# A change to a kernel

A Trainium2 kernel in Tile for eight cores. Each change is traced through the code before it is run; then its result is given, and at the end why.

## The inputs

From the reference program:

~~~python
D_MODEL = 1024
BATCH = 1
SEQ = 1024
DEPTH = 1
D_SSM = 1024
D_ATTN = 1024
D_MIX = D_SSM + D_ATTN
SSM_HEAD_DIM = 64
SSM_HEADS = D_SSM // SSM_HEAD_DIM
SSM_GROUPS = 2
SSM_HPG = SSM_HEADS // SSM_GROUPS
D_STATE = 128
D_CONV = 5
CHUNK = 128
CONV_CH = D_SSM + 2 * SSM_GROUPS * D_STATE
ATTN_HEAD_DIM = 64
ATTN_HEADS = D_ATTN // ATTN_HEAD_DIM
KV_HEADS = 4
Q_PER_KV = ATTN_HEADS // KV_HEADS
WINDOW = 128
BLK = 128
NUM_BUCKETS = 32
MAX_DISTANCE = 128
MAX_EXACT = 8
EPS = 1e-6
NEG_INF = -1e30
PROJ_SIZES = [
    D_SSM,
    CONV_CH,
    2 * SSM_HEADS,
    ATTN_HEADS * ATTN_HEAD_DIM,
    KV_HEADS * ATTN_HEAD_DIM,
    KV_HEADS * ATTN_HEAD_DIM,
    D_ATTN,
]
D_PROJ = int(sum(PROJ_SIZES))
PROJ_SPLITS = [int(s) for s in np.cumsum(PROJ_SIZES)[:-1]]
kernel_name = "hymba_ssd_swa_bidir_layer"
_drawn_inputs = setup_float32
def setup_float32(seed: int = 0) -> dict:
    key = jax.random.key(0)
    ks = jax.random.split(key, 16)
    f32 = jnp.float32
    x = jax.random.normal(ks[0], (BATCH, SEQ, D_MODEL), f32)
    norm_in_g = 1.0 + 0.02 * jax.random.normal(ks[1], (D_MODEL,), f32)
    w_in = jax.random.normal(ks[2], (D_MODEL, D_PROJ), f32) * D_MODEL ** -0.5
    conv_w = jax.random.normal(ks[3], (D_CONV, CONV_CH), f32) * D_CONV ** -0.5
    conv_b = 0.02 * jax.random.normal(ks[4], (CONV_CH,), f32)
    dt0 = jnp.exp(jax.random.uniform(ks[5], (2, SSM_HEADS), f32,
                                     math.log(1e-3), math.log(1e-1)))
    dt_bias = dt0 + jnp.log(-jnp.expm1(-dt0))
    a_log = jnp.log(jax.random.uniform(ks[6], (2, SSM_HEADS), f32, 1.0, 16.0))
    d_skip = 1.0 + 0.1 * jax.random.normal(ks[7], (SSM_HEADS,), f32)
    ssd_norm_g = 1.0 + 0.02 * jax.random.normal(ks[8], (D_SSM,), f32)
    rel_bias = 0.1 * jax.random.normal(ks[9], (NUM_BUCKETS, ATTN_HEADS), f32)
    sink = 0.5 * jax.random.normal(ks[10], (ATTN_HEADS,), f32)
    attn_norm_g = 1.0 + 0.02 * jax.random.normal(ks[11], (D_ATTN,), f32)
    w_out = jax.random.normal(ks[12], (DEPTH, D_MIX, D_MODEL), f32) * D_MIX ** -0.5
    final_norm_g = 1.0 + 0.02 * jax.random.normal(ks[13], (D_MODEL,), f32)
    return {"x": x, "norm_in_g": norm_in_g, "w_in": w_in, "conv_w": conv_w,
            "conv_b": conv_b, "dt_bias": dt_bias, "a_log": a_log, "d_skip": d_skip,
            "ssd_norm_g": ssd_norm_g, "rel_bias": rel_bias, "sink": sink,
            "attn_norm_g": attn_norm_g, "w_out": w_out, "final_norm_g": final_norm_g}
def setup_float32(seed=0):
    import zlib
    import numpy as np
    out = dict(_drawn_inputs(seed))
    spreads = {}
    factors = {'conv_b': 3.514,
     'ssd_norm_g': 6.181,
     'sink': 8.0,
     'attn_norm_g': 5.653,
     'final_norm_g': 2.738}
    for name, (base, spread) in spreads.items():
        noise = np.random.default_rng([zlib.crc32(name.encode()), seed]).standard_normal(out[name].shape)
        drawn = base * np.exp(spread * noise) if base else spread * noise
        out[name] = __import__('jax').numpy.asarray(drawn.astype(out[name].dtype))
    for name, factor in factors.items():
        out[name] = (out[name] * factor).astype(out[name].dtype)
    return out
def setup_inputs():
    return {k: jnp.asarray(v).astype(jnp.bfloat16) for k, v in setup_float32(0).items()}
~~~

## The kernel

This version passes the check below. Lines that stand in the diff are not repeated here, as marked.

~~~python
import math
import numpy as np
import ml_dtypes
from concourse import mybir
import concourse.bass as bass
BF = mybir.dt.bfloat16
F32 = mybir.dt.float32
# ... lines 8 to 13 stand in the diff
def dump(name, ap):
    if _dbg is not None:
        _dbg(name, ap)
def input_shard_spec():
    return {}
def _consts():
    t = np.arange(128)
    eye = np.eye(128)
    ule = (t[:, None] <= t[None, :]).astype(np.float32)
    uge = (t[:, None] >= t[None, :]).astype(np.float32)
    sgt = (t[:, None] > t[None, :]).astype(np.float32)
    slt = (t[:, None] < t[None, :]).astype(np.float32)
    ones = np.ones((128, 128), np.float32)
    j = np.arange(512)
    rel = j - 255
    half = 16
    n = np.abs(rel)
    nf = np.maximum(n, 1).astype(np.float32)
    large = 8 + (np.log(nf / np.float32(8)) / np.float32(math.log(16.0)) * np.float32(8)).astype(np.int32)
    large = np.minimum(large, half - 1)
    bucket = (rel > 0).astype(np.int32) * half + np.where(n < 8, n, large)
    oh = np.zeros((128, 512), np.float32)
    inw = n <= 128
    oh[bucket[inw], j[inw]] = 1.0
    oh[32, ~inw] = -1e30
    return np.concatenate([eye, ule, uge, sgt, slt, ones, eye[::-1], oh], axis=1).astype(ml_dtypes.bfloat16)
def _edges():
    e = np.zeros((8, 4), np.float32)
    e[0, 0] = -1e30
    e[7, 1] = -1e30
    e[:, 2] = 1.0
    e[:, 3] = 1.0
    e[0, 2] = 0.0
    e[7, 3] = 0.0
    return e
def kernel(tc, ins, outs):
    nc = tc.nc
    out = outs[0]
    V, S, P, T = nc.vector, nc.scalar, nc.gpsimd, nc.tensor
    cst_d = nc.inline_tensor(_consts(), name="cst_tab")
    edge_d = nc.inline_tensor(_edges(), name="edge_tab")
    vd = nc.dram_tensor("vd_scratch", [16, 512], BF)
# ... lines 56 to 63 stand in the diff
        def st(shape, dt, name):
            return sb.tile(shape, dt, name=name, tag=SHARE.get(name, name))
        def pa(name, shape=(128, 512), dt=F32):
            return ps.tile(list(shape), dt, name=name, tag="A", bufs=6)
        def pt(name, shape=(128, 1024), dt=BF):
            return ps.tile(list(shape), dt, name=name, tag="T", bufs=2)
        flip = [0]
        def evac(out_ap, in_ap, eng=None):
            if eng is None:
                eng = "VS"[flip[0] % 2]
                flip[0] += 1
            if eng == "V":
# ... lines 76 to 83 stand in the diff
        SGT = cst[:, 384:512]
# ... lines 85 to 208 stand in the diff
        S.activation(lu[:], eu[:], ACT.Ln, bias=ONE32)
        dt = st([128, 32], F32, "dt")
# ... lines 211 to 264 stand in the diff
        Xf = st([128, 16, 64], BF, "Xf")
        Xb = st([128, 16, 64], BF, "Xb")
        V.tensor_tensor(out=Xf[:], in0=xs3, in1=bch(dt[:, 0:16]), op=ALU.mult)
# ... lines 268 to 348 stand in the diff
                    T.matmul(qp[:, j * 128:(j + 1) * 128], Wq[hf][:, k, j * 128:(j + 1) * 128], hT[:, k, OWN], start=(k == 0), stop=(k == 7))
            qv = qp[:].rearrange("p (a m s) -> p a m s", a=2, m=2)
            for e in range(2):
                for aa in range(2):
                    o_ = qT[aa * 64:(aa + 1) * 64, hf * 4:(hf + 1) * 4, :].rearrange("p (m e) s -> p e m s", e=2)[:, e]
                    i_ = qv[e * 64:(e + 1) * 64, aa]
                    if e == aa:
# ... lines 356 to 412 stand in the diff
        rs_ = st([128, 2], F32, "rs_")
        r2v = rcv2[:].rearrange("p c (d f) -> p c d f", d=2)
        for g in range(2):
            tmp = []
            for di in range(2):
                yo = pa("yo")
                T.matmul(yo[:].rearrange("p (c f) -> p c f", c=4), bc[:, 2 + g, :], r2v[:, g * 4:(g + 1) * 4, di, :], start=True, stop=True)
                tt = st([128, 8, 64], F32, f"yt{g}{di}")
                V.tensor_tensor(out=tt[:], in0=yo[:].rearrange("p (h d) -> p h d", h=8),
# ... lines 422 to 444 stand in the diff
                    T.matmul(oacc[i][:], yT[:, k, :], wt[:, k % 4, i * 512:(i + 1) * 512], start=False, stop=(which == 0 and k == 7))
        fs = st([128, 2], F32, "fs")
        for i in range(2):
            S.activation(junk[:, i * 512:(i + 1) * 512], oacc[i][:], ACT.Square, accum_out=fs[:, i:i + 1])
        fr = st([128, 1], F32, "fr")
        P.tensor_tensor(out=fr[:], in0=fs[:, 0:1], in1=fs[:, 1:2], op=ALU.add)
        rstd_of(fr[:], fr[:], 1024.0)
        mine = st([128, 1024], BF, "mine")
        for i in range(2):
            V.scalar_tensor_tensor(out=mine[:, i * 512:(i + 1) * 512], in0=oacc[i][:], scalar=fr[:], in1=gfin[:, i * 512:(i + 1) * 512],
                                   op0=ALU.mult, op1=ALU.mult)
        every = st([128, 8, 1024], BF, "every")
        with tc.collective(replica_groups=GROUPS, shared_outs=[every[:]], sems=1) as cc:
            (recv,) = cc.sems
            inc = cc.remote_dma_broadcast_einops(every[:], mine[:], remote_sem=recv, repeat="R p f -> S p R f")
            cc.wait_inc(recv, inc, acquire=[every[:]])
        nc.sync.dma_start(out=out[0].rearrange("(r p) f -> p r f", p=128), in_=every[:])
~~~

## The check

Each version is built for the chip and then run in the instruction-level simulator with its race detector on. The run must end, and the outputs must be finite and agree with the reference within bounds. A version can fail by a data race, a semaphore race, a deadlock, NaN or inf, wrong values, a read of memory that it has not written, or a refusal by the build. The simulator fills memory that was never written with NaN and refuses most reads of bytes that still belong to an earlier tile. Tile gives a tile its slot at its first write; tiles of one tag take their slots in the order in which the code first writes them, while other ready work may be reordered; a deadlock over slots is found when the kernel is built.

## Change 1, to the kernel above

~~~diff
--- before.py
+++ after.py
@@ -8,6 +8,7 @@
 ACT = mybir.ActivationFunctionType
 ALU = mybir.AluOpType
 AX = mybir.AxisListType
+ET = mybir.EngineType
 GROUPS = [list(range(8))]
 EPS = 1e-6
 _dbg = None
@@ -56,8 +57,8 @@
     x = ins["x"]
     w_in = ins["w_in"]
     w_out = ins["w_out"]
-    pid = nc.sync.partition_id()
-    with tc.sbuf_pool(name="sb", bufs=1) as sb, tc.psum_pool(name="ps", bufs=1) as ps:
+    with tc.sbuf_pool(name="sb", bufs=1) as sb, tc.psum_pool(name="ps", bufs=1) as ps, \
+            tc.manual_schedule(engines={ET.PE, ET.DVE, ET.Activation, ET.Pool, ET.SP}):
         SHARE = {"every": "dg", "Wo0": "Wbc", "Wo1": "Wxs0", "Wo2": "Wxs1", "Wo3": "Wkv", "Sf": "af", "Sb": "ab",
                  "yt00": "Xf", "yt01": "Xb", "yt10": "Xfd", "yt11": "Xbd", "snd2": "snd", "yd": "E", "oat": "x0",
                  "ya": "x2", "zs": "gin", "mine": "xn1", "xn0": "xn1", "xn2": "xs", "gas": "xsD"}
@@ -76,8 +77,31 @@
                 V.tensor_copy(out=out_ap, in_=in_ap)
             else:
                 S.activation(out_ap, in_ap, ACT.Copy)
-        cst = st([128, 1408], BF, "cst")
-        nc.scalar.dma_start(out=cst[:], in_=cst_d[:, :])
+        def after(inst, dep, why):
+            tc.add_manual_dep(inst.ins, dep.ins.name,
+                              mybir.DependencyInfo(mybir.DependencyClass.Sync, mybir.DependencyReason.DATA), reason=why)
+        cst = st([128, 896], BF, "cst")
+        nc.sync.dma_start(out=cst[:], in_=cst_d[:, 0:896])
+        oht = st([33, 512], BF, "oht")
+        rb = st([33, 16], BF, "rb")
+        cwr = st([6, 1536], BF, "cwr")
+        cbr = st([1, 1024], BF, "cbr")
+        gro = st([1, 1024], BF, "gro")
+        gsm = st([16, 128], BF, "gsm")
+        small = st([128, 96], BF, "small")
+        P.memset(rb[:], 1.0)
+        nc.scalar.dma_start(out=cwr[0:5, :], in_=ins["conv_w"][:, :])
+        nc.scalar.dma_start(out=cwr[5:6, :], in_=ins["conv_b"][:].unsqueeze(0))
+        nc.scalar.dma_start(out=gro[:], in_=ins["norm_in_g"][:].unsqueeze(0))
+        nc.scalar.dma_start(out=small[:, 32:64], in_=ins["a_log"][:, :].flatten().partition_broadcast(128))
+        pid = nc.sync.partition_id()
+        offs = [((pid + 7) & 7) * 128, pid * 128, ((pid + 1) & 7) * 128]
+        X = {}
+        for b in (1, 0, 2):
+            X[b] = st([128, 1024], BF, f"x{b}")
+            nc.sync.dma_start(out=X[b][:], in_=x[0, bass.ds(offs[b], 128), :])
+        edge = st([128, 4], F32, "edge")
+        nc.sync.dma_start(out=edge[:], in_=edge_d[bass.ds(pid, 1), :].squeeze(0).partition_broadcast(128))
         I = cst[:, 0:128]
         ULE = cst[:, 128:256]
         UGE = cst[:, 256:384]
@@ -85,124 +109,167 @@
         SLT = cst[:, 512:640]
         ONES = cst[:, 640:768]
         FLIP = cst[:, 768:896]
-        OH = cst[0:33, 896:1408]
-        rb = st([33, 16], BF, "rb")
-        P.memset(rb[:], 1.0)
-        nc.scalar.dma_start(out=rb[0:32, :], in_=ins["rel_bias"][:, :])
-        cwr = st([6, 1536], BF, "cwr")
-        nc.scalar.dma_start(out=cwr[0:5, :], in_=ins["conv_w"][:, :])
-        nc.scalar.dma_start(out=cwr[5:6, :], in_=ins["conv_b"].unsqueeze(0) if hasattr(ins["conv_b"], "unsqueeze") else ins["conv_b"][:].unsqueeze(0))
-        cbr = st([1, 1024], BF, "cbr")
-        nc.scalar.dma_start(out=cbr[:], in_=ins["conv_b"][0:1024].unsqueeze(0))
-        gin = st([128, 1024], BF, "gin")
-        nc.scalar.dma_start(out=gin[:], in_=ins["norm_in_g"][:].partition_broadcast(128))
-        xb = []
-        offs = [((pid + 7) & 7) * 128, pid * 128, ((pid + 1) & 7) * 128]
-        for b in (1, 0, 2):
-            xt = st([128, 1024], BF, f"x{b}")
-            nc.sync.dma_start(out=xt[:], in_=x[0, bass.ds(offs[b], 128), :])
-            xb.append((b, xt))
-        x_own = xb[0][1]
-        edge = st([128, 4], F32, "edge")
-        nc.sync.dma_start(out=edge[:], in_=edge_d[bass.ds(pid, 1), :].squeeze(0).partition_broadcast(128))
+        chain = []
+        def big(eng, **kw):
+            d = eng.dma_start(**kw)
+            if len(chain) >= 3:
+                after(d, chain[-3], "load window")
+            chain.append(d)
+            return d
         def wload(name, c0, n):
             t = st([128, 8, n], BF, name)
-            nc.sync.dma_start(out=t[:], in_=w_in[:, c0:c0 + n].rearrange("(k p) c -> p k c", p=128))
+            for hh in range(2):
+                big(nc.sync, out=t[:, hh * 4:(hh + 1) * 4, :],
+                    in_=w_in[hh * 512:(hh + 1) * 512, c0:c0 + n].rearrange("(k p) c -> p k c", p=128))
             return t
         Wbc = wload("Wbc", 2048, 544)
-        Wxs = [wload(f"Wxs{i}", 1024 + 512 * i, 512) for i in range(2)]
-        gsm = st([16, 128], BF, "gsm")
-        nc.scalar.dma_start(out=gsm[0:8, :], in_=ins["ssd_norm_g"][:].rearrange("(k p) -> k p", p=128))
-        nc.scalar.dma_start(out=gsm[8:16, :], in_=ins["attn_norm_g"][:].rearrange("(k p) -> k p", p=128))
-        small = st([128, 96], BF, "small")
+        nc.scalar.dma_start(out=cbr[:], in_=ins["conv_b"][0:1024].unsqueeze(0))
         nc.scalar.dma_start(out=small[:, 0:32], in_=ins["dt_bias"][:, :].flatten().partition_broadcast(128))
-        nc.scalar.dma_start(out=small[:, 32:64], in_=ins["a_log"][:, :].flatten().partition_broadcast(128))
         nc.scalar.dma_start(out=small[:, 64:80], in_=ins["d_skip"][:].partition_broadcast(128))
         nc.scalar.dma_start(out=small[:, 80:96], in_=ins["sink"][:].partition_broadcast(128))
+        nc.scalar.dma_start(out=oht[:], in_=cst_d[0:33, 896:1408])
+        nc.scalar.dma_start(out=rb[0:32, :], in_=ins["rel_bias"][:, :])
+        Wxs = [wload(f"Wxs{i}", 1024 + 512 * i, 512) for i in range(2)]
         Wkv = wload("Wkv", 3616, 512)
         Wq = [wload(f"Wq{i}", 2592 + 512 * i, 512) for i in range(2)]
         biasT = st([128, 16, 384], BF, "biasT")
-        vps = pa("vps", (16, 512))
-        T.matmul(vps[:], rb[:], OH, start=True, stop=True)
-        vsb = st([16, 512], BF, "vsb")
-        V.tensor_copy(out=vsb[:], in_=vps[:])
-        nc.scalar.dma_start(out=vd[:, :], in_=vsb[:])
-        vtoe = bass.AP(vd, 0, [[1, 128], [512, 16], [1, 384]])
-        nc.scalar.dma_start(out=biasT[:], in_=vtoe)
-        Wz = [wload(f"Wz{i}", 512 * i, 512) for i in range(2)]
-        Wga = [wload(f"Wga{i}", 4128 + 512 * i, 512) for i in range(2)]
-        Wo = []
-        for i in range(4):
-            t = st([128, 4, 1024], BF, f"Wo{i}")
-            r0 = ((i + 2) % 4) * 512
-            nc.sync.dma_start(out=t[:], in_=w_out[0, r0:r0 + 512, :].rearrange("(k p) c -> p k c", p=128))
-            Wo.append(t)
-        gfin = st([128, 1024], BF, "gfin")
-        nc.scalar.dma_start(out=gfin[:], in_=ins["final_norm_g"][:].partition_broadcast(128))
         cst32 = st([128, 4], F32, "cst32")
         P.memset(cst32[:, 0:1], -0.5)
         P.memset(cst32[:, 1:2], 1.0)
+        kpad = st([128, 4, 384], BF, "kpad")
+        P.memset(kpad[:], 0.0)
         NHALF = cst32[:, 0:1]
         ONE32 = cst32[:, 1:2]
         def rstd_of(dst, ss, n):
             P.tensor_scalar(out=dst, in0=ss, scalar1=1.0 / n, scalar2=EPS, op0=ALU.mult, op1=ALU.add)
             P.tensor_tensor(out=dst, in0=dst, in1=NHALF.to_broadcast(list(dst.shape)), op=ALU.pow)
-        hT = st([128, 8, 384], BF, "hT")
-        junk = st([128, 1024], BF, "junk")
-        for b, xt in xb:
-            ss = st([128, 1], F32, f"ss{b}")
-            S.activation(junk[:], xt[:], ACT.Square, accum_out=ss[:])
-            r = st([128, 1], F32, f"rs{b}")
-            rstd_of(r[:], ss[:], 1024.0)
-            if b != 1:
-                r2 = st([128, 1], F32, f"rse{b}")
-                P.tensor_tensor(out=r2[:], in0=r[:], in1=edge[:, 2 + b // 2:3 + b // 2], op=ALU.mult)
-                r = r2
-            xn = st([128, 1024], BF, f"xn{b}")
-            V.scalar_tensor_tensor(out=xn[:], in0=xt[:], scalar=r[:], in1=gin[:], op0=ALU.mult, op1=ALU.mult)
-            tp = pt(f"tpx{b}")
-            for k in range(8):
-                T.transpose(tp[:, k * 128:(k + 1) * 128], xn[:, k * 128:(k + 1) * 128], I)
-            tpv = tp[:].rearrange("p (k s) -> p k s", k=8)
-            evac(hT[:, 0:4, b * 128:(b + 1) * 128], tpv[:, 0:4, :], "V")
-            evac(hT[:, 4:8, b * 128:(b + 1) * 128], tpv[:, 4:8, :], "S")
+        gin = st([128, 1024], BF, "gin")
+        for i in range(2):
+            gb = pa("gb")
+            T.matmul(gb[:], ONES[0:1, :], gro[:, i * 512:(i + 1) * 512], start=True, stop=True)
+            evac(gin[:, i * 512:(i + 1) * 512], gb[:], "SV"[i])
         cps = pa("cps", (128, 72))
         for t in range(12):
             T.matmul(cps[:, t * 6:(t + 1) * 6], cwr[:, t * 128:(t + 1) * 128], cst[0:6, 0:6], start=True, stop=True)
         cw = st([128, 12, 6], F32, "cw")
         V.tensor_copy(out=cw[:].rearrange("p a b -> p (a b)"), in_=cps[:])
-        gps = pa("gps", (128, 16))
-        T.matmul(gps[:], gsm[:], cst[0:16, 0:16], start=True, stop=True)
-        gcol = st([128, 16], F32, "gcol")
-        V.tensor_copy(out=gcol[:], in_=gps[:])
         dg = st([128, 12, 5, 128], BF, "dg")
-        order = [8, 9, 10, 11, 0, 1, 2, 3, 4, 5, 6, 7]
-        for n, t in enumerate(order):
+        def diag(t, eng):
+            if eng == "P":
+                P.tensor_tensor(out=dg[:, t, :, :], in0=I.unsqueeze(1).to_broadcast([128, 5, 128]),
+                                in1=cw[:, t, 0:5].unsqueeze(2).to_broadcast([128, 5, 128]), op=ALU.mult)
+                return
             for k in range(5):
-                eng = P if (n * 5 + k) % 4 == 3 else V
-                eng.tensor_scalar(out=dg[:, t, k, :], in0=I, scalar1=cw[:, t, k:k + 1], scalar2=None, op0=ALU.mult)
+                if eng == "V":
+                    V.tensor_scalar(out=dg[:, t, k, :], in0=I, scalar1=cw[:, t, k:k + 1], scalar2=None, op0=ALU.mult)
+                else:
+                    S.activation(dg[:, t, k, :], I, ACT.Copy, scale=cw[:, t, k:k + 1])
+        hT = st([128, 8, 384], BF, "hT")
+        junk = st([128, 1024], BF, "junk")
+        ssq, rsx = {}, {}
+        for b in (1, 0, 2):
+            ssq[b] = st([128, 1], F32, f"ss{b}")
+            S.activation(junk[:], X[b][:], ACT.Square, accum_out=ssq[b][:])
+            rsx[b] = st([128, 1], F32, f"rs{b}")
+            rstd_of(rsx[b][:], ssq[b][:], 1024.0)
+            if b != 1:
+                P.tensor_tensor(out=rsx[b][:], in0=rsx[b][:], in1=edge[:, 2 + b // 2:3 + b // 2], op=ALU.mult)
+            if b == 1:
+                diag(10, "P")
+            elif b == 0:
+                diag(11, "P")
         negA = st([128, 32], F32, "negA")
-        S.activation(negA[:], small[:, 32:64], ACT.Exp)
+        xg = {}
+        xg[1] = st([128, 1024], BF, "xn1")
+        V.tensor_tensor(out=xg[1][:], in0=X[1][:], in1=gin[:], op=ALU.mult)
+        diag(8, "V")
+        for b in (1, 0, 2):
+            if b != 1:
+                xg[b] = st([128, 1024], BF, f"xn{b}")
+                V.tensor_tensor(out=xg[b][:], in0=X[b][:], in1=gin[:], op=ALU.mult)
+            V.tensor_scalar(out=xg[b][:], in0=xg[b][:], scalar1=rsx[b][:], scalar2=None, op0=ALU.mult)
+            tp = pt(f"tpx{b}")
+            for k in range(8):
+                T.transpose(tp[:, k * 128:(k + 1) * 128], xg[b][:, k * 128:(k + 1) * 128], I)
+            tpv = tp[:].rearrange("p (k s) -> p k s", k=8)
+            evac(hT[:, 0:4, b * 128:(b + 1) * 128], tpv[:, 0:4, :], "V")
+            evac(hT[:, 4:8, b * 128:(b + 1) * 128], tpv[:, 4:8, :], "S")
+            if b == 1:
+                diag(9, "V")
         OWN = slice(128, 256)
         HAL = slice(126, 258)
         xpre = st([128, 12, 132], BF, "xpre")
-        def proj_pre(tiles, wt, c0):
+        def proj_pre(tiles, wt, c0, eng):
             pp = pa("pp_pre", (128, 3 * 132))
             n = len(tiles)
             for i, t in enumerate(tiles):
                 for k in range(8):
                     T.matmul(pp[:, i * 132:(i + 1) * 132], wt[:, k, c0 + i * 128:c0 + (i + 1) * 128], hT[:, k, HAL],
                              start=(k == 0), stop=(k == 7))
-            evac(xpre[:, tiles[0]:tiles[0] + n, :].rearrange("p a b -> p (a b)"), pp[:, 0:n * 132])
-        proj_pre([8, 9], Wbc, 0)
-        proj_pre([10, 11], Wbc, 256)
+            evac(xpre[:, tiles[0]:tiles[0] + n, :].rearrange("p a b -> p (a b)"), pp[:, 0:n * 132], eng)
+        bc = st([128, 4, 128], BF, "bc")
+        def conv_bc(i):
+            pc = pa("pc", (128, 128))
+            for k in range(5):
+                T.matmul(pc[:], dg[:, 8 + i, k, :], xpre[:, 8 + i, k:k + 128], start=(k == 0), stop=(k == 4))
+            S.activation(bc[:, i, :], pc[:], ACT.Silu, bias=cw[:, 8 + i, 5:6])
+        xs = st([128, 1024], BF, "xs")
+        def conv_xs(hf):
+            pc = pa("pcx")
+            T.matmul(pc[:], ONES[0:1, :], cbr[:, hf * 512:(hf + 1) * 512], start=True, stop=False)
+            for t in range(4):
+                for k in range(5):
+                    T.matmul(pc[:, t * 128:(t + 1) * 128], xpre[:, hf * 4 + t, k:k + 128], dg[:, hf * 4 + t, k, :],
+                             start=False, stop=(k == 4 and t == 3))
+            S.activation(xs[:, hf * 512:(hf + 1) * 512], pc[:], ACT.Silu)
         dps = pa("dps", (128, 32))
         for k in range(8):
             T.matmul(dps[:], hT[:, k, OWN], Wbc[:, k, 512:544], start=(k == 0), stop=(k == 7))
+        proj_pre([8, 9], Wbc, 0, "V")
+        proj_pre([10, 11], Wbc, 256, "S")
+        diag(3, "S")
+        diag(0, "P")
+        diag(1, "P")
+        diag(2, "P")
         u = st([128, 32], F32, "u")
         V.tensor_tensor(out=u[:], in0=dps[:], in1=small[:, 0:32], op=ALU.add)
         nu = st([128, 32], F32, "nu")
         V.scalar_tensor_tensor(out=nu[:], in0=u[:], scalar=-1.0, in1=u[:], op0=ALU.mult, op1=ALU.min)
+        for t in (4, 5, 6, 7):
+            diag(t, "V")
+        vps = pa("vps", (16, 512))
+        T.matmul(vps[:], rb[:], oht[:], start=True, stop=True)
+        vsb = st([16, 512], BF, "vsb")
+        evac(vsb[:], vps[:], "S")
+        nc.scalar.dma_start(out=vd[:, :], in_=vsb[:])
+        big(nc.sync, out=biasT[:], in_=bass.AP(vd, 0, [[1, 128], [512, 16], [1, 384]]))
+        Wz = [wload(f"Wz{i}", 512 * i, 512) for i in range(2)]
+        Wga = [wload(f"Wga{i}", 4128 + 512 * i, 512) for i in range(2)]
+        gps = pa("gps", (128, 16))
+        nc.scalar.dma_start(out=gsm[0:8, :], in_=ins["ssd_norm_g"][:].rearrange("(k p) -> k p", p=128))
+        nc.scalar.dma_start(out=gsm[8:16, :], in_=ins["attn_norm_g"][:].rearrange("(k p) -> k p", p=128))
+        for i in range(4):
+            conv_bc(i)
+        proj_pre([0, 1, 2], Wxs[0], 0, "V")
+        proj_pre([3], Wxs[0], 384, "S")
+        conv_xs(0)
+        cbp = pa("cbp", (128, 256))
+        for g in range(2):
+            T.matmul(cbp[:, g * 128:(g + 1) * 128], bc[:, g, :], bc[:, 2 + g, :], start=True, stop=True)
+        cbf = st([128, 2, 128], BF, "cbf")
+        cbb = st([128, 2, 128], BF, "cbb")
+        cbv = cbp[:].rearrange("p (g l) -> p g l", g=2)
+        V.tensor_tensor(out=cbf[:], in0=cbv, in1=ULE.unsqueeze(1).to_broadcast([128, 2, 128]), op=ALU.mult)
+        V.tensor_tensor(out=cbb[:], in0=cbv, in1=UGE.unsqueeze(1).to_broadcast([128, 2, 128]), op=ALU.mult)
+        tpb = pt("tpb", (128, 256))
+        for g in range(2):
+            T.transpose(tpb[:, g * 128:(g + 1) * 128], bc[:, g, :], I)
+        Bsn = st([128, 2, 128], BF, "Bsn")
+        V.tensor_copy(out=Bsn[:].rearrange("p a b -> p (a b)"), in_=tpb[:])
+        proj_pre([4, 5, 6], Wxs[1], 0, "V")
+        proj_pre([7], Wxs[1], 384, "S")
+        conv_xs(1)
+        S.activation(negA[:], small[:, 32:64], ACT.Exp)
         eu = st([128, 32], F32, "eu")
         S.activation(eu[:], nu[:], ACT.Exp)
         lu = st([128, 32], F32, "lu")
@@ -211,54 +278,33 @@
         V.scalar_tensor_tensor(out=dt[:], in0=u[:], scalar=0.0, in1=lu[:], op0=ALU.max, op1=ALU.add)
         a = st([128, 32], BF, "a")
         V.scalar_tensor_tensor(out=a[:], in0=dt[:], scalar=-1.0, in1=negA[:], op0=ALU.mult, op1=ALU.mult)
-        dump("dt", dt[:])
-        bc = st([128, 4, 128], BF, "bc")
-        for i in range(4):
-            pc = pa("pc", (128, 128))
-            for k in range(5):
-                T.matmul(pc[:], dg[:, 8 + i, k, :], xpre[:, 8 + i, k:k + 128], start=(k == 0), stop=(k == 4))
-            S.activation(bc[:, i, :], pc[:], ACT.Silu, bias=cw[:, 8 + i, 5:6])
-        dump("bc", bc[:])
-        proj_pre([0, 1, 2], Wxs[0], 0)
-        proj_pre([3], Wxs[0], 384)
-        proj_pre([4, 5, 6], Wxs[1], 0)
-        proj_pre([7], Wxs[1], 384)
-        xs = st([128, 1024], BF, "xs")
+        af = st([128, 16, 128], BF, "af")
+        ab = st([128, 16, 128], BF, "ab")
+        def bc128(o, c, m, q, eng):
+            hs = slice(q * 8, (q + 1) * 8)
+            eng.tensor_tensor(out=o[:, hs, :], in0=a[:, c + q * 8:c + (q + 1) * 8].unsqueeze(2).to_broadcast([128, 8, 128]),
+                              in1=m.unsqueeze(1).to_broadcast([128, 8, 128]), op=ALU.mult)
+        for q in range(2):
+            bc128(af, 0, ULE, q, V)
+            bc128(ab, 16, UGE, q, P)
         for hf in range(2):
-            pc = pa("pcx")
-            T.matmul(pc[:], ONES[0:1, :], cbr[:, hf * 512:(hf + 1) * 512], start=True, stop=False)
-            for t in range(4):
-                for k in range(5):
-                    T.matmul(pc[:, t * 128:(t + 1) * 128], xpre[:, hf * 4 + t, k:k + 128], dg[:, hf * 4 + t, k, :],
-                             start=False, stop=(k == 4 and t == 3))
-            S.activation(xs[:, hf * 512:(hf + 1) * 512], pc[:], ACT.Silu)
-        dump("xs", xs[:])
+            kp = pa("kp", (128, 384))
+            for k in range(8):
+                T.matmul(kp[:], Wkv[:, k, hf * 128:(hf + 1) * 128], hT[:, k, :], start=(k == 0), stop=(k == 7))
+            evac(kpad[0:64, hf * 2, :], kp[0:64, :], "S")
+            evac(kpad[64:128, hf * 2 + 1, :], kp[64:128, :], "V")
         cps2 = pa("cps2", (128, 64))
         T.matmul(cps2[:, 0:16], ULE, a[:, 0:16], start=True, stop=True)
         T.matmul(cps2[:, 16:32], UGE, a[:, 16:32], start=True, stop=True)
         T.matmul(cps2[:, 32:64], ONES, a[:], start=True, stop=True)
         ecs = st([128, 64], F32, "ecs")
         S.activation(ecs[:], cps2[:], ACT.Exp)
-        af = st([128, 16, 128], BF, "af")
-        ab = st([128, 16, 128], BF, "ab")
-        V.tensor_tensor(out=af[:], in0=a[:, 0:16].unsqueeze(2).to_broadcast([128, 16, 128]),
-                        in1=ULE.unsqueeze(1).to_broadcast([128, 16, 128]), op=ALU.mult)
-        P.tensor_tensor(out=ab[:], in0=a[:, 16:32].unsqueeze(2).to_broadcast([128, 16, 128]),
-                        in1=UGE.unsqueeze(1).to_broadcast([128, 16, 128]), op=ALU.mult)
         E = st([128, 16, 128], BF, "E")
         for q in range(4):
             gp = pa("gp")
             T.matmul(gp[:], SGT, af[:, q * 4:(q + 1) * 4, :].rearrange("p a b -> p (a b)"), start=True, stop=False)
             T.matmul(gp[:], SLT, ab[:, q * 4:(q + 1) * 4, :].rearrange("p a b -> p (a b)"), start=False, stop=True)
             S.activation(E[:, q * 4:(q + 1) * 4, :].rearrange("p a b -> p (a b)"), gp[:], ACT.Exp)
-        cbp = pa("cbp", (128, 256))
-        for g in range(2):
-            T.matmul(cbp[:, g * 128:(g + 1) * 128], bc[:, g, :], bc[:, 2 + g, :], start=True, stop=True)
-        cbf = st([128, 2, 128], BF, "cbf")
-        cbb = st([128, 2, 128], BF, "cbb")
-        cbv = cbp[:].rearrange("p (g l) -> p g l", g=2)
-        V.tensor_tensor(out=cbf[:], in0=cbv, in1=ULE.unsqueeze(1).to_broadcast([128, 2, 128]), op=ALU.mult)
-        V.tensor_tensor(out=cbb[:], in0=cbv, in1=UGE.unsqueeze(1).to_broadcast([128, 2, 128]), op=ALU.mult)
         xs3 = xs[:].rearrange("p (h d) -> p h d", h=16)
         def bch(ap):
             return ap.unsqueeze(2).to_broadcast([128, 16, 64])
@@ -268,81 +314,28 @@
         P.tensor_tensor(out=Xb[:], in0=xs3, in1=bch(dt[:, 16:32]), op=ALU.mult)
         Xfd = st([128, 16, 64], BF, "Xfd")
         Xbd = st([128, 16, 64], BF, "Xbd")
-        V.tensor_tensor(out=Xfd[:], in0=Xf[:], in1=bch(E[:, :, 127]), op=ALU.mult)
-        V.tensor_tensor(out=Xbd[:], in0=Xb[:], in1=bch(E[:, :, 0]), op=ALU.mult)
-        xsD = st([128, 16, 64], BF, "xsD")
-        P.tensor_tensor(out=xsD[:], in0=xs3, in1=bch(small[:, 64:80]), op=ALU.mult)
-        tpb = pt("tpb", (128, 256))
-        for g in range(2):
-            T.transpose(tpb[:, g * 128:(g + 1) * 128], bc[:, g, :], I)
-        Bsn = st([128, 2, 128], BF, "Bsn")
-        V.tensor_copy(out=Bsn[:].rearrange("p a b -> p (a b)"), in_=tpb[:])
-        snd = st([128, 8, 264], BF, "snd")
-        for di, Xd in ((0, Xfd), (1, Xbd)):
-            for g in range(2):
-                sp = pa("sp")
-                T.matmul(sp[:], Bsn[:, g, :], Xd[:, g * 8:(g + 1) * 8, :].rearrange("p a b -> p (a b)"), start=True, stop=True)
-                evac(snd[:, g * 4:(g + 1) * 4, di * 128:(di + 1) * 128], sp[:].rearrange("p (d f) -> p d f", d=4))
-        sdec = snd[:, :, 256:264].bitcast(F32)
-        P.tensor_copy(out=sdec.rearrange("p d (r h) -> p d r h", r=2),
-                      in_=ecs[:, 32:64].rearrange("p (r d h) -> p d r h", r=2, d=8))
-        rcv = st([128, 8, 264], BF, "rcv")
-        with tc.collective(replica_groups=GROUPS, shared_outs=[rcv[:]], sems=1) as cc:
-            (recv,) = cc.sems
-            inc = cc.remote_dma_broadcast_einops(rcv[:], snd[:], remote_sem=recv, rearrange="R p S f -> S p R f")
-            cc.wait_inc(recv, inc, acquire=[rcv[:]])
-        snd2 = st([128, 8, 256], BF, "snd2")
-        rdec = rcv[:, :, 256:264].bitcast(F32)
-        P.memset(snd2[:, 0, 0:128], 0.0)
-        P.memset(snd2[:, 7, 128:256], 0.0)
-        car = st([128, 2, 2, 2, 64], F32, "car")
-        P.memset(car[:], 0.0)
-        for stp in range(7):
-            for di in range(2):
-                c = stp if di == 0 else 7 - stp
-                cn = c + 1 if di == 0 else c - 1
-                for h in range(2):
-                    V.scalar_tensor_tensor(out=car[:, (stp + 1) % 2, di, h, :], in0=car[:, stp % 2, di, h, :],
-                                           scalar=rdec[:, c, di * 2 + h:di * 2 + h + 1],
-                                           in1=rcv[:, c, di * 128 + h * 64:di * 128 + (h + 1) * 64],
-                                           op0=ALU.mult, op1=ALU.add)
-                P.tensor_copy(out=snd2[:, cn, di * 128:(di + 1) * 128],
-                              in_=car[:, (stp + 1) % 2, di, :, :].rearrange("p a b -> p (a b)"))
-        rcv2 = st([128, 8, 256], BF, "rcv2")
-        with tc.collective(replica_groups=GROUPS, shared_outs=[rcv2[:]], sems=1) as cc:
-            (recv,) = cc.sems
-            inc = cc.remote_dma_broadcast_einops(rcv2[:], snd2[:], remote_sem=recv, rearrange="R p S f -> S p R f")
-            cc.wait_inc(recv, inc, acquire=[rcv2[:]])
-        Sf = st([128, 16, 128], BF, "Sf")
-        Sb = st([128, 16, 128], BF, "Sb")
-        for g in range(2):
-            hs = slice(g * 8, (g + 1) * 8)
-            V.tensor_tensor(out=Sf[:, hs, :], in0=E[:, hs, :], in1=cbf[:, g, :].unsqueeze(1).to_broadcast([128, 8, 128]), op=ALU.mult)
-            V.tensor_tensor(out=Sb[:, hs, :], in0=E[:, hs, :], in1=cbb[:, g, :].unsqueeze(1).to_broadcast([128, 8, 128]), op=ALU.mult)
-        yd = st([128, 1024], F32, "yd")
-        for g in range(2):
-            yp = pa("yp")
-            T.matmul(yp[:], I, xsD[:, g * 8:(g + 1) * 8, :].rearrange("p a b -> p (a b)"), start=True, stop=False)
-            for h in range(8):
-                T.matmul(yp[:, h * 64:(h + 1) * 64], Sf[:, g * 8 + h, :], Xf[:, g * 8 + h, :], start=False, stop=False)
-                T.matmul(yp[:, h * 64:(h + 1) * 64], Sb[:, g * 8 + h, :], Xb[:, g * 8 + h, :], start=False, stop=(h == 7))
-            evac(yd[:, g * 512:(g + 1) * 512], yp[:])
-        kpad = st([128, 4, 384], BF, "kpad")
-        P.memset(kpad[:], 0.0)
-        for hf in range(2):
-            kp = pa("kp", (128, 384))
-            for k in range(8):
-                T.matmul(kp[:], Wkv[:, k, hf * 128:(hf + 1) * 128], hT[:, k, :], start=(k == 0), stop=(k == 7))
-            evac(kpad[0:64, hf * 2, :], kp[0:64, :])
-            evac(kpad[64:128, hf * 2 + 1, :], kp[64:128, :])
         vv = st([128, 3, 256], BF, "vv")
         for b in range(3):
             vp = pa("vp", (128, 256))
             for k in range(8):
                 T.matmul(vp[:], hT[:, k, b * 128:(b + 1) * 128], Wkv[:, k, 256:512], start=(k == 0), stop=(k == 7))
-            evac(vv[:, b, :], vp[:])
+            evac(vv[:, b, :], vp[:], "S")
+        V.tensor_tensor(out=Xfd[:], in0=Xf[:], in1=bch(E[:, :, 127]), op=ALU.mult)
+        V.tensor_tensor(out=Xbd[:], in0=Xb[:], in1=bch(E[:, :, 0]), op=ALU.mult)
+        snd = st([128, 8, 264], BF, "snd")
+        cdv = ecs[:, 32:64].rearrange("p (r d h) -> p d r h", r=2, d=8)
+        shi = snd[:, :, 256:260].rearrange("p d (r h) -> p d r h", r=2)
+        slo = snd[:, :, 260:264].rearrange("p d (r h) -> p d r h", r=2)
+        P.tensor_copy(out=shi, in_=cdv)
+        P.tensor_tensor(out=slo, in0=cdv, in1=shi, op=ALU.subtract)
+        for di, Xd in ((0, Xfd), (1, Xbd)):
+            for g in range(2):
+                sp = pa("sp")
+                T.matmul(sp[:], Bsn[:, g, :], Xd[:, g * 8:(g + 1) * 8, :].rearrange("p a b -> p (a b)"), start=True, stop=True)
+                evac(snd[:, g * 4:(g + 1) * 4, di * 128:(di + 1) * 128], sp[:].rearrange("p (d f) -> p d f", d=4), "VS"[g])
+        rcv = st([128, 8, 264], BF, "rcv")
         qT = st([128, 8, 128], BF, "qT")
-        for hf in range(2):
+        def qproj(hf):
             qp = pa("qp")
             for j in range(4):
                 for k in range(8):
@@ -356,57 +349,138 @@
                         V.tensor_scalar(out=o_, in0=i_, scalar1=0.125, scalar2=None, op0=ALU.mult)
                     else:
                         S.activation(o_, i_, ACT.Copy, scale=0.125)
-        V.tensor_scalar(out=biasT[:, :, 0:128], in0=biasT[:, :, 0:128], scalar1=edge[:, 0:1], scalar2=None, op0=ALU.add)
-        V.tensor_scalar(out=biasT[:, :, 256:384], in0=biasT[:, :, 256:384], scalar1=edge[:, 1:2], scalar2=None, op0=ALU.add)
+        Sf = st([128, 16, 128], BF, "Sf")
+        Sb = st([128, 16, 128], BF, "Sb")
+        yd = st([128, 1024], F32, "yd")
+        xsD = st([128, 16, 64], BF, "xsD")
+        with tc.collective(replica_groups=GROUPS, shared_outs=[rcv[:]], sems=1) as cc:
+            (recv,) = cc.sems
+            inc = cc.remote_dma_broadcast_einops(rcv[:], snd[:], remote_sem=recv, rearrange="R p S f -> S p R f")
+            P.tensor_tensor(out=xsD[:], in0=xs3, in1=bch(small[:, 64:80]), op=ALU.mult)
+            cc.wait_inc(recv, inc, acquire=[rcv[:]])
+        nsk = st([128, 16], F32, "nsk")
+        V.tensor_scalar(out=nsk[:], in0=small[:, 80:96], scalar1=-1.0, scalar2=None, op0=ALU.mult)
+        for g in range(2):
+            hs = slice(g * 8, (g + 1) * 8)
+            V.tensor_tensor(out=Sf[:, hs, :], in0=E[:, hs, :], in1=cbf[:, g, :].unsqueeze(1).to_broadcast([128, 8, 128]), op=ALU.mult)
+            V.tensor_tensor(out=Sb[:, hs, :], in0=E[:, hs, :], in1=cbb[:, g, :].unsqueeze(1).to_broadcast([128, 8, 128]), op=ALU.mult)
+        qproj(0)
+        S.activation(biasT[:, :, 0:128], biasT[:, :, 0:128], ACT.Identity, bias=edge[:, 0:1])
+        S.activation(biasT[:, :, 256:384], biasT[:, :, 256:384], ACT.Identity, bias=edge[:, 1:2])
+        snd2 = st([128, 8, 256], BF, "snd2")
+        rdec = st([128, 8, 4], F32, "rdec")
+        P.tensor_tensor(out=rdec[:], in0=rcv[:, :, 256:260], in1=rcv[:, :, 260:264], op=ALU.add)
+        P.memset(snd2[:, 0, 0:128], 0.0)
+        P.memset(snd2[:, 7, 128:256], 0.0)
+        car = st([128, 2, 2, 2, 64], F32, "car")
+        P.memset(car[:], 0.0)
+        for stp in range(7):
+            cf, cb_ = stp, 7 - stp
+            for h in range(2):
+                V.scalar_tensor_tensor(out=car[:, (stp + 1) % 2, 0, h, :], in0=car[:, stp % 2, 0, h, :],
+                                       scalar=rdec[:, cf, h:h + 1], in1=rcv[:, cf, h * 64:(h + 1) * 64],
+                                       op0=ALU.mult, op1=ALU.add)
+            S.activation(snd2[:, cf + 1, 0:128], car[:, (stp + 1) % 2, 0, :, :].rearrange("p a b -> p (a b)"), ACT.Copy)
+            P.tensor_tensor(out=car[:, (stp + 1) % 2, 1], in0=car[:, stp % 2, 1], in1=rdec[:, cb_, 2:4].unsqueeze(2).to_broadcast([128, 2, 64]), op=ALU.mult)
+            P.tensor_tensor(out=car[:, (stp + 1) % 2, 1], in0=car[:, (stp + 1) % 2, 1], in1=rcv[:, cb_, 128:256].rearrange("p (h d) -> p h d", h=2), op=ALU.add)
+            S.activation(snd2[:, cb_ - 1, 128:256], car[:, (stp + 1) % 2, 1, :, :].rearrange("p a b -> p (a b)"), ACT.Copy)
+        for g in range(2):
+            yp = pa("yp")
+            T.matmul(yp[:], I, xsD[:, g * 8:(g + 1) * 8, :].rearrange("p a b -> p (a b)"), start=True, stop=False)
+            for h in range(8):
+                T.matmul(yp[:, h * 64:(h + 1) * 64], Sf[:, g * 8 + h, :], Xf[:, g * 8 + h, :], start=False, stop=False)
+                T.matmul(yp[:, h * 64:(h + 1) * 64], Sb[:, g * 8 + h, :], Xb[:, g * 8 + h, :], start=False, stop=(h == 7))
+            evac(yd[:, g * 512:(g + 1) * 512], yp[:], "VS"[g])
+        qproj(1)
+        rcv2 = st([128, 8, 256], BF, "rcv2")
+        with tc.collective(replica_groups=GROUPS, shared_outs=[rcv2[:]], sems=1) as cc:
+            (recv,) = cc.sems
+            inc = cc.remote_dma_broadcast_einops(rcv2[:], snd2[:], remote_sem=recv, rearrange="R p S f -> S p R f")
+            cc.wait_inc(recv, inc, acquire=[rcv2[:]])
+        Wo = []
+        for i in range(4):
+            t = st([128, 4, 1024], BF, f"Wo{i}")
+            r0 = ((i + 2) % 4) * 512
+            for hh in range(2):
+                big(nc.sync, out=t[:, hh * 2:(hh + 1) * 2, :], in_=w_out[0, r0 + hh * 256:r0 + (hh + 1) * 256, :].rearrange("(k p) c -> p k c", p=128))
+            Wo.append(t)
+        gfin = st([128, 1024], BF, "gfin")
+        nc.sync.dma_start(out=gfin[:], in_=ins["final_norm_g"][:].partition_broadcast(128))
         mx = st([128, 16], F32, "mx")
         nm = st([128, 16], F32, "nm")
         den = st([128, 16], F32, "den")
         oat = st([128, 16, 64], BF, "oat")
-        for hf in range(2):
-            op_ = pa("op_")
-            for j in range(4):
-                for aa in range(2):
-                    h = hf * 8 + aa * 4 + j
-                    sp = pa("sps", (128, 384))
-                    T.matmul(sp[:], FLIP, biasT[:, h, :], start=True, stop=False)
-                    T.matmul(sp[:], qT[:, hf * 4 + j, :], kpad[:, hf * 2 + aa, :], start=False, stop=True)
-                    V.reduce_max(out=mx[:, h:h + 1], in_=sp[:], axis=AX.X)
-                    V.tensor_scalar(out=nm[:, h:h + 1], in0=mx[:, h:h + 1], scalar1=small[:, 80 + h:81 + h], scalar2=None, op0=ALU.max)
-                    V.tensor_scalar(out=nm[:, h:h + 1], in0=nm[:, h:h + 1], scalar1=-1.0, scalar2=None, op0=ALU.mult)
-                    pb = sb.tile([128, 384], BF, name="pb", tag="pb", bufs=3)
-                    S.activation(pb[:], sp[:], ACT.Exp, bias=nm[:, h:h + 1], accum_out=den[:, h:h + 1])
-                    tpp = pt("tpp", (128, 384))
-                    for b in range(3):
-                        T.transpose(tpp[:, b * 128:(b + 1) * 128], pb[:, b * 128:(b + 1) * 128], I)
-                    pT = sb.tile([128, 384], BF, name="pT", tag="pT", bufs=3)
-                    evac(pT[:], tpp[:])
-                    kv = hf * 2 + aa
-                    for b in range(3):
-                        T.matmul(op_[:, (h % 8) * 64:(h % 8 + 1) * 64], pT[:, b * 128:(b + 1) * 128], vv[:, b, kv * 64:(kv + 1) * 64],
-                                 start=(b == 0), stop=(b == 2))
-            hs = slice(hf * 8, (hf + 1) * 8)
-            es = st([128, 8], F32, f"es{hf}")
-            V.tensor_tensor(out=es[:], in0=nm[:, hs], in1=small[:, 80 + hf * 8:88 + hf * 8], op=ALU.add)
-            S.activation(es[:], es[:], ACT.Exp)
-            V.tensor_tensor(out=es[:], in0=es[:], in1=den[:, hs], op=ALU.add)
-            rd = st([128, 8], F32, f"rd{hf}")
-            V.reciprocal(out=rd[:], in_=es[:])
-            V.tensor_tensor(out=oat[:, hs, :], in0=op_[:].rearrange("p (h d) -> p h d", h=8), in1=rd[:].unsqueeze(2).to_broadcast([128, 8, 64]), op=ALU.mult)
-        dump("oat", oat[:])
+        heads = [(hf, j, aa) for hf in range(2) for j in range(4) for aa in range(2)]
+        SP, PB, PT_, OP = {}, {}, {}, {}
+        def hid(i):
+            hf, j, aa = heads[i]
+            return hf * 8 + aa * 4 + j
+        def a_scores(i):
+            hf, j, aa = heads[i]
+            h = hid(i)
+            SP[i] = pa("sps", (128, 384))
+            T.matmul(SP[i][:], FLIP, biasT[:, h, :], start=True, stop=False)
+            T.matmul(SP[i][:], qT[:, hf * 4 + j, :], kpad[:, hf * 2 + aa, :], start=False, stop=True)
+            V.tensor_reduce(out=mx[:, h:h + 1], in_=SP[i][:], axis=AX.X, op=ALU.max, negate=True)
+            V.tensor_tensor(out=nm[:, h:h + 1], in0=mx[:, h:h + 1], in1=nsk[:, h:h + 1], op=ALU.min)
+        def a_exp(i):
+            h = hid(i)
+            PB[i] = sb.tile([128, 384], BF, name="pb", tag="pb", bufs=3)
+            S.activation(PB[i][:], SP[i][:], ACT.Exp, bias=nm[:, h:h + 1], accum_out=den[:, h:h + 1])
+        def a_tr(i):
+            tpp = pt("tpp", (128, 384))
+            for b in range(3):
+                T.transpose(tpp[:, b * 128:(b + 1) * 128], PB[i][:, b * 128:(b + 1) * 128], I)
+            PT_[i] = sb.tile([128, 384], BF, name="pT", tag="pT", bufs=3)
+            evac(PT_[i][:], tpp[:], "VS"[i % 2])
+        def a_pv(i):
+            hf, j, aa = heads[i]
+            h = hid(i)
+            if i % 8 == 0:
+                OP[hf] = pa("op_")
+            kv = hf * 2 + aa
+            for b in range(3):
+                T.matmul(OP[hf][:, (h % 8) * 64:(h % 8 + 1) * 64], PT_[i][:, b * 128:(b + 1) * 128], vv[:, b, kv * 64:(kv + 1) * 64],
+                         start=(b == 0), stop=(b == 2))
+            if i % 8 == 7:
+                hs = slice(hf * 8, (hf + 1) * 8)
+                es = st([128, 8], F32, f"es{hf}")
+                V.tensor_tensor(out=es[:], in0=nm[:, hs], in1=nsk[:, hs], op=ALU.subtract)
+                S.activation(es[:], es[:], ACT.Exp)
+                V.tensor_tensor(out=es[:], in0=es[:], in1=den[:, hs], op=ALU.add)
+                rd = st([128, 8], F32, f"rd{hf}")
+                V.reciprocal(out=rd[:], in_=es[:])
+                V.tensor_tensor(out=oat[:, hs, :], in0=OP[hf][:].rearrange("p (h d) -> p h d", h=8),
+                                in1=rd[:].unsqueeze(2).to_broadcast([128, 8, 64]), op=ALU.mult)
+        for i in range(19):
+            if i < 16:
+                a_scores(i)
+            if 1 <= i < 17:
+                a_exp(i - 1)
+            if 2 <= i < 18:
+                a_tr(i - 2)
+            if i >= 3:
+                a_pv(i - 3)
+        T.matmul(gps[:], gsm[:], cst[0:16, 0:16], start=True, stop=True)
+        gcol = st([128, 16], F32, "gcol")
+        V.tensor_copy(out=gcol[:], in_=gps[:])
         zs = st([128, 1024], BF, "zs")
         gas = st([128, 1024], BF, "gas")
-        for dst, W in ((zs, Wz), (gas, Wga)):
-            for i in range(2):
-                zp = pa("zp")
-                for k in range(8):
-                    T.matmul(zp[:], hT[:, k, OWN], W[i][:, k, :], start=(k == 0), stop=(k == 7))
-                S.activation(dst[:, i * 512:(i + 1) * 512], zp[:], ACT.Silu)
+        def gate(dst, W, i):
+            zp = pa("zp")
+            for k in range(8):
+                T.matmul(zp[:], hT[:, k, OWN], W[i][:, k, :], start=(k == 0), stop=(k == 7))
+            S.activation(dst[:, i * 512:(i + 1) * 512], zp[:], ACT.Silu)
+        gate(gas, Wga, 0)
+        gate(gas, Wga, 1)
         ya = st([128, 1024], BF, "ya")
         V.tensor_tensor(out=ya[:], in0=oat[:].rearrange("p a b -> p (a b)"), in1=gas[:], op=ALU.mult)
         ssa = st([128, 1], F32, "ssa")
         S.activation(junk[:], ya[:], ACT.Square, accum_out=ssa[:])
         ra = st([128, 1], F32, "ra")
         rstd_of(ra[:], ssa[:], 1024.0)
+        gate(zs, Wz, 0)
+        gate(zs, Wz, 1)
         V.tensor_scalar(out=ya[:], in0=ya[:], scalar1=ra[:], scalar2=None, op0=ALU.mult)
         ys = st([128, 1024], BF, "ys")
         sss = st([128, 2], F32, "sss")
@@ -422,23 +496,26 @@
                                 in1=ecs[:, di * 16 + g * 8:di * 16 + g * 8 + 8].unsqueeze(2).to_broadcast([128, 8, 64]), op=ALU.mult)
                 tmp.append(tt[:].rearrange("p a b -> p (a b)"))
             sl = slice(g * 512, (g + 1) * 512)
-            P.tensor_tensor(out=tmp[0], in0=tmp[0], in1=tmp[1], op=ALU.add)
             V.tensor_tensor(out=tmp[0], in0=tmp[0], in1=yd[:, sl], op=ALU.add)
+            V.tensor_tensor(out=tmp[0], in0=tmp[0], in1=tmp[1], op=ALU.add)
             V.tensor_tensor(out=ys[:, sl], in0=tmp[0], in1=zs[:, sl], op=ALU.mult)
             S.activation(junk[:, sl], ys[:, sl], ACT.Square, accum_out=sss[:, g:g + 1])
             rstd_of(rs_[:, g:g + 1], sss[:, g:g + 1], 512.0)
+        for g in range(2):
+            sl = slice(g * 512, (g + 1) * 512)
             V.tensor_scalar(out=ys[:, sl], in0=ys[:, sl], scalar1=rs_[:, g:g + 1], scalar2=None, op0=ALU.mult)
-        dump("ys", ys[:])
         oacc = [pa(f"oacc{i}") for i in range(2)]
         for i in range(2):
-            T.matmul(oacc[i][:], I, x_own[:, i * 512:(i + 1) * 512], start=True, stop=False)
+            T.matmul(oacc[i][:], I, X[1][:, i * 512:(i + 1) * 512], start=True, stop=False)
         for which, y in ((1, ya), (0, ys)):
             tp = pt("tpy")
             for k in range(8):
                 T.transpose(tp[:, k * 128:(k + 1) * 128], y[:, k * 128:(k + 1) * 128], I)
             yT = st([128, 8, 128], BF, f"yT{which}")
-            V.tensor_tensor(out=yT[:], in0=tp[:].rearrange("p (k s) -> p k s", k=8),
-                            in1=gcol[:, which * 8:(which + 1) * 8].unsqueeze(2).to_broadcast([128, 8, 128]), op=ALU.mult)
+            for hh in range(2):
+                ks = slice(hh * 4, (hh + 1) * 4)
+                V.tensor_tensor(out=yT[:, ks, :], in0=tp[:].rearrange("p (k s) -> p k s", k=8)[:, ks, :],
+                                in1=gcol[:, which * 8 + hh * 4:which * 8 + hh * 4 + 4].unsqueeze(2).to_broadcast([128, 4, 128]), op=ALU.mult)
             for k in range(8):
                 wt = Wo[(0 if which == 1 else 2) + k // 4]
                 for i in range(2):
~~~

### Trace

1. The diff, hunk by hunk.
 - Header: adds the name `ET`.
 - Pool line: opens `tc.manual_schedule` over PE, DVE, Activation, Pool and SP.
 - Setup: adds `after`; `cst` shrinks to 896 columns; new tiles `oht` and `gro`; small loads and `pid` move.
 - Loads: `wload` splits in two through `big`; `biasT` is loaded on SP; `gin` is built by matmul.
 - Front: `dg` is built on three engines; the norm becomes gain then rstd; convolutions, `cbf`/`cbb` and `Bsn` move up.
 - Middle: `af`/`ab` in halves; `kpad`/`vv` move up; decay goes as bf16 high and low parts in `snd`; `xsD` sits inside the first collective; the backward carry runs on Pool.
 - Attention: pipelined in four stages, with `nsk` and a negated maximum.
 - Tail: gates, `gps`, `ys` scaling and the `yT` evacuation are reordered.

2. Manual order. Can fixed per-engine orders cycle? Every data dependency points backwards in the code, so code order executes them all. Only a slot can point forwards: a tile first written before the last access of the tile whose slot it needs. The shared tags, the four `yt` ones aside, are checked for that.
 - `xn1` then `xn0`: `xg[1]` ends with its eight transposes in trip b=1; `xg[0]` is first written in trip b=0, after them. `mine` is at the end.
 - `xn2` then `xs`: transposed in trip b=2; `xs` is first written in `conv_xs(0)`.
 - `af`/`ab` then `Sf`/`Sb`: last read by the `gp` matmuls, before the Sf loop.
 - `E` then `yd`: last read in the Sf/Sb loop; `yd` is written after it. Both are 4096 bytes.
 - `snd` then `snd2`: the first collective precedes the memsets of `snd2`.
 - `xsD` then `gas`, `gin` then `zs`, `x0` then `oat`, `x2` then `ya`: each earlier tile has its last reader first. `Wbc`, `Wxs`, `Wkv` are all read before the Wo loads; `dg` is read only by the convolutions.
 No forward edge here.

3. PSUM. Tag A has 6 slots, tag T has 2, each one bank: 8 banks. Is the early `gps = pa(...)` a held slot? Its first write is `T.matmul(gps[:], ...)` after attention, and the slot comes at first write, so it holds nothing earlier. `dps` lives across two `pp_pre`, until `u`: three live at most. Attention trips:
 - i=0: sps0. i=1: sps1, then exp of sps0 frees it. i=3: sps3 with sps2 pending, and op_ for head 0.
 - i=10: sps10, sps9; `a_pv(7)` reads OP[0] for `oat`. i=11: OP[1] starts.
 - i=18: only `a_pv(15)`.
 At most about four. The `pb` tile of head i is written in trip i+1 and read in trip i+2: two live of three. `pT` likewise. tpp is evacuated in its own trip. This closes.

4. SP chain. `if len(chain) >= 3: after(d, chain[-3], ...)`: load 0 to 2 have no edge, load 3 waits for load 0, and so on backwards only. `biasT` on SP waits for `vd`, hence for `vsb`, `vps`, `rb` and `oht`. Does anything before `vps` on PE need a load behind `biasT`? PE needs cst, gro, cwr, x, edge and Wbc, all issued earlier on SP or ACT. No cycle.

5. DRAM hop. The write is `nc.scalar.dma_start(out=vd[:, :], in_=vsb[:])`, the read is on `nc.sync` with `bass.AP(vd, 0, [[1, 128], [512, 16], [1, 384]])`. Could only a shared queue have ordered them? The Trainium skill's DMA page says two DMAs on one queue are not ordered in completion, so the kernel's former same-queue form needed a completion wait too. The AP names the same handle, and the dependency hook follows accesses to it; no printed line shows how for DRAM. The highest element is 127+7680+383=8190, below 8192. Nothing printed breaks the edge; a residual risk remains.

6. First reads. `oht` takes `cst_d[0:33, 896:1408]`, inside 1408 columns; no later read of `cst` goes past 896. `rb` is set to 1.0 in 33 rows, then rows 0:32 are loaded, leaving row 32 at 1.0. `gin`: `ONES[0:1, :]` times `gro` gives each gain in all 128 partitions, exact in bf16. `dg`: 10, 11 on Pool, 8, 9 on DVE, 3 on ACT, 0, 1, 2 on Pool, 4 to 7 on DVE: all twelve. `cw` is copied before all of them. `kpad` is cleared on Pool before the evacuations into 0:64 and 64:128. `gsm` is loaded before its matmul.

7. Operands. Pool reads `cw`, `I`, `ecs`, `rcv`, `car`: all SBUF. ACT takes a `[128,1]` scale in `diag(3, "S")`; the ScalarE page allows pointer scale, although it notes Copy gets its own operand handling. `ACT.Identity` carries the pointer bias. DVE has at most one PSUM tensor per instruction. The two evacuations of `tp` on DVE and ACT share a bank, and so do `V.tensor_reduce` and the exp on sps; bank tracking serialises them. `kp` is read at different quadrants.

8. Space. The growth is oht 1024, gro 2048, rdec 128, nsk 64, less cst 1024 and two `rse` tiles of 32: 2176 bytes. The total, with shared tags at their largest: through edge 16640; weights 82432 gives 99072; biasT to xn1 gives 143744; xpre to E gives 165792; Xf to rcv2 gives 194400; gfin to pT gives 201248; the rest gives 207776. Against about 208 KiB there are about 5,000 bytes left. It fits.

9. Decay. `shi` is bf16 of `cdv`; `slo` is `cdv - shi`; both land in columns 256:264, four each, and evacuations fill 0:256, so all 264 are written before the send. `rdec` is their fp32 sum, about 16 bits. Column r*2+h for destination d matches `rdec[:, cf, h:h + 1]` and `rdec[:, cb_, 2:4]`.
 Carry trips: stp=0 has cf=0, cb_=7, writing snd2 slots 1 and 6; stp=3 has cf=3, cb_=4, slots 4 and 3; stp=6 has cf=6, cb_=1, slots 7 and 0. The memsets fill forward 0 and backward 7. DVE and Pool write different `di` halves of `car`; the ACT copies follow through tracked dependencies. Pool lanes read only their own partitions.

10. Collective. `xsD` on Pool stands between the send and `cc.wait_inc(recv, inc, acquire=[rcv[:]])`. It reads `xs`, `small` and writes `xsD`, none of them sent or received. Each collective keeps its own `recv`. Does it form a cycle over cores? The send precedes the wait on each core, and the operands of `xsD` wait for nothing remote. Whether the builder objects to an ordinary instruction there is not shown.

11. Values. `mx` is -max; `nm` = min(-max, -sink) = -max(max, sink). `es` = nm - nsk = sink - M. Correct. Norm: x times gain in bf16, then times rstd: one extra bf16 rounding. Edge factors of zero still clear the halo on cores 0 and 7. `a` = -dt·exp(a_log) is unchanged. `yd` plus both `yt` terms is a reordered sum. `gcol[:, which*8+hh*4 ...]` matches blocks ks. PV groups run one after another in `op_`; a later start clears bits, not finished data.

12. Weighing. No failure was found. The riskiest new access is the SP read of `vd`, which rests on the tracked dependency from `vd[:, :]` through the same handle. Behind it stand `xsD` inside the collective and the pointer scale on Copy. The forecast is a pass.

Verdict before the run: it passes the check (chance of passing: 77 in 100).

### Result

The version passed the check.

## Why change 1 passed

A near version produced NaN or inf:

~~~text
concourse.bass_interp.WorkerFailure: Worker process crashed during simulation: 2 (exit code 1), 3 (exit code 1), 5 (exit code 1), 6 (exit code 1), 7 (exit code 1), 8 (exit code 1)
Worker 2 raised bass_rust.NonfiniteError: snd_610 has 128 nan elements, 0.3787878787878788%
(The other workers' errors are in this exception's `raised`, and on stderr.)
~~~

From that version to this one:

~~~diff
--- before.py
+++ after.py
@@ -137,4 +137,6 @@
         P.memset(cst32[:, 0:1], -0.5)
         P.memset(cst32[:, 1:2], 1.0)
+        kpad = st([128, 4, 384], BF, "kpad")
+        P.memset(kpad[:], 0.0)
         NHALF = cst32[:, 0:1]
         ONE32 = cst32[:, 1:2]
@@ -286,5 +288,4 @@
             bc128(af, 0, ULE, q, V)
             bc128(ab, 16, UGE, q, P)
-        kpad = st([128, 4, 384], BF, "kpad")
         for hf in range(2):
             kp = pa("kp", (128, 384))
@@ -323,7 +324,9 @@
         V.tensor_tensor(out=Xbd[:], in0=Xb[:], in1=bch(E[:, :, 0]), op=ALU.mult)
         snd = st([128, 8, 264], BF, "snd")
-        sdec = snd[:, :, 256:264].bitcast(F32)
-        P.tensor_copy(out=sdec.rearrange("p d (r h) -> p d r h", r=2),
-                      in_=ecs[:, 32:64].rearrange("p (r d h) -> p d r h", r=2, d=8))
+        cdv = ecs[:, 32:64].rearrange("p (r d h) -> p d r h", r=2, d=8)
+        shi = snd[:, :, 256:260].rearrange("p d (r h) -> p d r h", r=2)
+        slo = snd[:, :, 260:264].rearrange("p d (r h) -> p d r h", r=2)
+        P.tensor_copy(out=shi, in_=cdv)
+        P.tensor_tensor(out=slo, in0=cdv, in1=shi, op=ALU.subtract)
         for di, Xd in ((0, Xfd), (1, Xbd)):
             for g in range(2):
@@ -366,5 +369,6 @@
         S.activation(biasT[:, :, 256:384], biasT[:, :, 256:384], ACT.Identity, bias=edge[:, 1:2])
         snd2 = st([128, 8, 256], BF, "snd2")
-        rdec = rcv[:, :, 256:264].bitcast(F32)
+        rdec = st([128, 8, 4], F32, "rdec")
+        P.tensor_tensor(out=rdec[:], in0=rcv[:, :, 256:260], in1=rcv[:, :, 260:264], op=ALU.add)
         P.memset(snd2[:, 0, 0:128], 0.0)
         P.memset(snd2[:, 7, 128:256], 0.0)
~~~

The pass was easiest to lose in the chunk decay. `cdv` is fp32, but it travels in a BF tile. The near version stored it through `snd[:, :, 256:264].bitcast(F32)`, so each low half was later taken as a bf16 number. If bits 14 to 7 of that word are all ones and bits 6 to 0 are not zero, that half is a bf16 NaN, though the decay is finite.

The message fits: 128 NaN elements at 0.3787878787878788% means 33792 elements, or 128 × 264, so one column in 264. The `ONES` matmul gives every partition the same decay, so one bad half fills a whole column of 128. That the send is where the check ran is likely.

This version writes `shi` and `slo` as real bf16 values and sums them into fp32 `rdec`, so finite decays stay finite.

The kernel before the change had the same bitcast and passed. No line protected it; likely its low bits missed the pattern, and the new rounding of the normed input moved them.

The near version also prints no memset of `kpad`, whose unwritten halves enter the score matmul. That cannot reach `snd`. Here `P.memset(kpad[:], 0.0)` closes it. The rule comes from the bf16 format and the message; harm on a chip from the bitcast is not run.

The trace in hindsight. The forecast was right. Step 9 decided it: it follows `shi`, `slo`, the eight columns and `rdec`, but treats the split as a matter of precision and never asks why the bitcast went. Step 6 closes the `kpad` zeros. The sums of step 8 recount to 207776 and about 5,000 left, and the DRAM index of step 5 to 8190. Step 5 leaned on unseen dependency tracking for `vd`, and step 10 left open what the builder accepts inside the collective; the pass settles both for build and simulator. In step 10 the wait holds no engine by default, so `xsD` could not be held by it. The pointer scale on Copy, a doubt of step 7, was also accepted; a chip is not run.

To carry over. When fp32 data is packed by bitcast into a bf16 tile that is sent between cores, check whether any 16-bit half can read as a NaN, since an earlier pass may rest only on the values; a bf16 high part plus a bf16 remainder avoids it.
